# A change to a kernel

A Trainium2 kernel in raw Bass. Each change is traced through the code before it is run; then its result is given, and at the end why.

## The inputs

From the reference program:

~~~python
D_MODEL = 1024
BATCH = 1
SEQ = 1024
DEPTH = 1
DEC_BATCH = 8
DEC_SEQ = 8
PAST_LEN = 1024
PAGE_SIZE = 128
HEAD_DIM = 64
ATTN_GROUPS = ((128, 1), (512, 4), (2048, 16))
HEADS_PER_GROUP = 4
N_ATTN_HEADS = HEADS_PER_GROUP * len(ATTN_GROUPS)
ATTN_WIDTH = N_ATTN_HEADS * HEAD_DIM
ATTN_OUT_WIDTH = HEADS_PER_GROUP * HEAD_DIM
ROPE_THETA = 10000.0
SSD_D_INNER = D_MODEL
SSD_HEAD_DIM = 64
SSD_HEADS = SSD_D_INNER // SSD_HEAD_DIM
SSD_GROUPS = 2
SSD_HEADS_PER_GROUP = SSD_HEADS // SSD_GROUPS
SSD_STATE = 128
SSD_CONV = 4
SSD_CHUNK = 128
SSD_CONV_DIM = SSD_D_INNER + 2 * SSD_GROUPS * SSD_STATE
N_EXPERT_GROUPS = 4
EXPERTS_PER_GROUP = 8
N_EXPERTS = N_EXPERT_GROUPS * EXPERTS_PER_GROUP
TOP_K = 2
D_FF_EXPERT = 512
MOE_BLOCK = 128
NORM_EPS = 1e-6
IN_SPLITS = (ATTN_WIDTH, ATTN_WIDTH, ATTN_WIDTH, SSD_D_INNER, SSD_CONV_DIM, SSD_HEADS, D_MODEL, D_MODEL)
D_IN_PROJ = 6928
kernel_name = "hybrid_dilated_attn_ssd_hmoe_step"
~~~

The reference program's inputs, by name, type and shape:

~~~text
x_prompt: float32 [1, 1024, 1024]
x_sample: float32 [8, 8, 1024]
cache_kv_w128: float32 [1, 8, 128, 2, 4, 64]
cache_kv_w512: float32 [1, 8, 512, 2, 4, 64]
cache_kv_w2048: float32 [1, 8, 1024, 2, 4, 64]
state_conv: float32 [1, 8, 3, 1536]
state_ssm: float32 [1, 8, 16, 64, 128]
norm1_w: float32 [1, 1024]
w_in: float32 [1, 1024, 6928]
w_attn_br: float32 [1, 256, 1024]
w_ssd_br: float32 [1, 1024, 1024]
b_gate: float32 [1, 2, 1024]
w_out: float32 [1, 1024, 1024]
conv_w: float32 [1, 4, 1536]
conv_b: float32 [1, 1536]
dt_bias: float32 [1, 16]
A_log: float32 [1, 16]
D_skip: float32 [1, 16]
ssd_norm_w: float32 [1, 1024]
norm2_w: float32 [1, 1024]
w_router_coarse: float32 [1, 1024, 4]
b_router_coarse: float32 [1, 4]
w_router_fine: float32 [1, 1024, 32]
b_router_fine: float32 [1, 32]
w_expert_gate: float32 [1, 32, 1024, 512]
w_expert_up: float32 [1, 32, 1024, 512]
w_expert_down: float32 [1, 32, 512, 1024]
final_norm_w: float32 [1024]
~~~

## The kernel

This version passes the check below. Parts that the changes do not touch are left out, as marked.

~~~python
import concourse.bass as bass
from concourse import mybir
from contextlib import ExitStack, contextmanager
import numpy as np
f32 = mybir.dt.float32
bf16 = mybir.dt.bfloat16
f32r = mybir.dt.float32r
i32 = mybir.dt.int32
ALU = mybir.AluOpType
ACT = mybir.ActivationFunctionType
AX = mybir.AxisListType
ds = bass.ds
D = 1024
KT = D // 128
SEQ = 1024
NB, NT = 8, 8
SAMP = NB * NT
PAST = 1024
TILES = SEQ // 128 + 1
TOK = TILES * 128
HD = 64
HG = 4
GW = HG * HD
GROUPS = ((128, 1), (512, 4), (2048, 16))
AW = 3 * GW
DI = 1024
SH = 16
SN = 128
CONV = 4
XBC = DI + 4 * SN
ZOFF = 3 * AW
XOFF = ZOFF + DI
DTOFF = XOFF + XBC
GOFF = DTOFF + SH
NE = 32
FF = 512
NOVF = 16
# ... lines 38 to 40 left out
WCOL = 256
HIST = CONV - 1
TAIL = HIST * (1 + NB)
NCH = 384
# ... lines 45 to 47 left out
def one_pass(ap):
    return ap.bitcast(f32r)
def split(nc, dve, value, hi, lo):
    nc.vector.tensor_copy(one_pass(hi), value)
    dve.drain()
    nc.vector.tensor_tensor(one_pass(lo), value, hi, ALU.subtract)
    dve.drain()
def product(nc, out, pairs):
    n = len(pairs)
    for i, ((a_hi, a_lo), (b_hi, b_lo)) in enumerate(pairs):
        nc.tensor.matmul(out, one_pass(a_hi), one_pass(b_hi), start=(i == 0), stop=False)
        nc.tensor.matmul(out, one_pass(a_hi), one_pass(b_lo), start=False, stop=False)
# ... lines 60 to 72 stand in the diff
            return ctx.enter_context(nc.sbuf_tensor(f"a_{name}", shape, dt))
# ... lines 74 to 85 stand in the diff
        dtw = early[:, 7 * D + 512:7 * D + 512 + KT * SH].rearrange("p (k n) -> p k n", k=KT)
# ... lines 87 to 96 stand in the diff
        turned = ctx.enter_context(nc.psum_tensor("a_turned", [128, 2, KT, 128], f32))
# ... lines 98 to 113 stand in the diff
            return BLOCK_STEPS.index(i)
        def after_x(i):
            return i > 0 and PROJECT[i - 1][0] == "x"
        with nc.Block() as block:
            @block.sync
            def _(sp):
                def load_x(n):
                    if n >= 3:
# ... lines 122 to 150 stand in the diff
            def _(pool):
                nc.gpsimd.memset(xr[:, :, 0:HIST], 0.0).then_inc(s_zero, 1)
                for dst, src in ((dtw[:, :, :], w_in[:, :, DTOFF:DTOFF + SH]), (dt_bias[:, :], T["dt_bias"]),
                                 (conv_w[:, :, :], T["conv_w"]), (conv_b[:, :], T["conv_b"].rearrange("p a k -> p (a k)")),
                                 (a_log[:, :], T["A_log"])):
                    pool.dma_start(dst, src).then_inc(s_cw, 16)
                def move_cache(b):
                    for g, (window, _) in enumerate(GROUPS):
                        old = min(window, PAST)
                        keep = min(window, old + NT) - NT
                        pool.dma_start(T["s_kv"][g][0, b, 0:keep, :, :, :].rearrange("r a h d -> r (a h d)"),
                                       T["cache"][g][0, b, old - keep:old, :, :, :].rearrange("r a h d -> r (a h d)")
# ... lines 163 to 169 stand in the diff
                    if after_x(i):
                        for u in range(2):
                            n = 2 * PROJECT[i - 1][1] + u
                            pool.wait_ge(s_xt, n + 1)
                            pool.dma_start(T["xc_tm"][:, n * 128:(n + 1) * 128].rearrange("(t p) c -> p t c", p=128),
                                           xt[:, u, :, :]).then_inc(s_tst[u], 16)
                pool.dma_start(T["p_conv"][0, 0, :, :], tails[0:HIST, :]).then_inc(s_tst[0], 16)
                pool.dma_start(T["s_conv"][0].rearrange("b r c -> (b r) c"), tails[HIST:, :]).then_inc(s_tst[1], 16)
# ... lines 178 to 180 left out
            def _(dve):
                def scale_x(n):
# ... lines 183 to 186 left out
                    if n >= 3:
                        dve.wait_ge(s_turned, n - 2)
                    nc.vector.scalar_tensor_tensor(xn[:, u, :], x_in[:, u, :], ms[:, u, 1:2], w1b[:, :], ALU.mult, ALU.mult
                                                   ).then_inc(s_xn, 1)
                def low_x(n):
                    cols = slice(n * 128, (n + 1) * 128)
                    dve.wait_ge(s_xhi, n + 1)
# ... lines 194 to 206 stand in the diff
                    dve.drain()
                    nc.vector.tensor_scalar(da_cm, dt_cm[:, :], -1.0, None, ALU.mult)
                    dve.drain()
                    nc.vector.tensor_tensor(da_cm, dt_cm[:, :], da_cm, ALU.min).then_inc(s_dt, 1)
                    dve.wait_ge(s_dta, 2)
# ... lines 212 to 216 left out
                    for kind, dst in enumerate((T["dt_tm"], T["da_tm"])):
                        nc.vector.tensor_copy(dst[:, :, :], p_dt[:, kind * TILES * SH:(kind + 1) * TILES * SH].rearrange(
                            "p (t h) -> p t h", h=SH))
                    dve.drain()
                    nc.vector.memset(sums[:, :, REAL:], 0.0)
                    dve.drain()
                def convolve(n):
                    u = n % 2
                    dve.wait_ge(s_xr, n + 1)
                    dve.wait_ge(s_hist[u], (n // 2 + 1) * 16)
                    if n >= 2:
                        dve.wait_ge(s_cst[u], n // 2 * 16)
                        dve.wait_ge(s_pe, 3 * (n - 1))
                    sample = sums[:, u, SEQ:REAL].rearrange("p (b t) -> p b t", b=NB)
                    for k in range(CONV):
                        tap = conv_w[:, n, k:k + 1]
                        for dst, src in ((sums[:, u, 0:SEQ], xr[:, u, k:k + SEQ]), (sample, xs[:, u, :, k:k + NT])):
                            if k == 0:
                                last = nc.vector.tensor_scalar(dst, src, tap, conv_b[:, n:n + 1], ALU.mult, ALU.add)
                            else:
                                last = nc.vector.scalar_tensor_tensor(dst, src, tap, dst, ALU.mult, ALU.add)
                        if k < CONV - 1:
                            dve.drain()
                    last.then_inc(s_sums, 1)
                def take_turned(n):
                    u = n % 2
                    if n >= 2:
                        dve.wait_ge(s_tst[u], n // 2 * 16)
                    for f in range(3):
                        q = 3 * n + f
                        dve.wait_ge(s_pe, q + 1)
                        if f < 2:
                            nc.vector.tensor_copy(xt[:, u, 4 * f:4 * f + 4, :], pt[q % 2]).then_inc(s_ev, 1)
                        else:
                            nc.vector.tensor_copy(xt[:, u, 8, :], pt[q % 2][:, 0, :])
                            nc.vector.tensor_copy(tails[:, n * 128:(n + 1) * 128], pt[q % 2][0:TAIL, 1, :])
                            dve.drain()
                            dve.sem_inc(s_ev, 1)
                            dve.sem_inc(s_xt, 1)
# ... lines 256 to 258 left out
                split_block(0)
# ... lines 260 to 263 left out
                        scale_x(n + 2)
                dve.wait_ge(s_cw, 80)
                split(nc, dve, dtw[:, :, :], dtw_hi[:, :, :], dtw_lo[:, :, :])
                dve.sem_inc(s_dtw, 1)
                split_block(1)
# ... lines 269 to 285 stand in the diff
                    u = n % 3
                    act.wait_ge(s_x[u], (n // 3 + 1) * 16)
                    nc.scalar.activation(junk, x_in[:, u, :], ACT.Square, accum_out=ms[:, u, 0:1])
                    act.drain()
                    nc.scalar.activation(ms[:, u, 1:2], ms[:, u, 0:1], ACT.Sqrt, bias=eps[:, :], scale=1.0 / D).then_inc(s_std, 1)
                def high_x(n):
# ... lines 292 to 304 stand in the diff
                        q = FIRST_UNIT[i] + c
                        act.wait_ge(s_acc, q + 1)
                        nc.scalar.copy(dt_cm[:, c * NCH:(c + 1) * NCH], acc[q % NACC][0:SH, 0:NCH]).then_inc(s_out, 1)
                    act.drain()
                    act.sem_inc(s_dta, 1)
                def step_sizes_log():
                    act.wait_ge(s_cw, 80)
                    nc.scalar.activation(a_log[:, :], a_log[:, :], ACT.Exp)
                    act.wait_ge(s_dt, 1)
                    nc.scalar.activation(da_cm, da_cm, ACT.Exp)
                    act.drain()
                    nc.scalar.activation(da_cm, da_cm, ACT.Ln, bias=1.0)
                    act.drain()
                    act.sem_inc(s_dta, 1)
                def take_x(i, n):
                    u = n % 2
                    if n >= 2:
                        act.wait_ge(s_sums, n - 1)
                    for c, (t0, m) in enumerate(CHUNKS):
                        q = FIRST_UNIT[i] + len(CHUNKS) * u + c
                        act.wait_ge(s_acc, q + 1)
                        src, m = acc[q % NACC], min(m, SEQ - t0)
                        last = nc.scalar.copy(xr[:, u, HIST + t0:HIST + t0 + m], src[:, 0:m])
                        if c == len(CHUNKS) - 1:
                            new = src[:, m:m + SAMP].rearrange("p (b t) -> p b t", b=NB)
                            nc.scalar.copy(xs[:, u, :, HIST:], new)
                            if n >= 2:
                                act.wait_ge(s_pe, 3 * (n - 1))
                            nc.scalar.copy(tail[:, u, 0:HIST], src[:, m - HIST:m])
                            last = nc.scalar.copy(tail[:, u, HIST:].rearrange("p (b t) -> p b t", b=NB), new[:, :, NT - HIST:])
                        last.then_inc(s_out, 1)
                    act.drain()
                    act.sem_inc(s_xr, 1)
                def silu(n):
                    u = n % 2
                    act.wait_ge(s_sums, n + 1)
                    nc.scalar.activation(sums[:, u, :], sums[:, u, :], ACT.Silu).then_inc(s_xc, 1)
                    act.wait_ge(s_xc, n + 1)
                    act.dma_start(T["xc_cm"][n * 128:(n + 1) * 128, :], sums[:, u, :]).then_inc(s_cst[u], 16)
                act.wait_ge(s_row, 1)
                nc.scalar.copy(w1t[:, :], acc[0][0:KT, 0:128]).then_inc(s_row_bc, 1)
# ... lines 346 to 348 left out
                nc.scalar.copy(w1b[:, :], turned[:, 0, :, :].rearrange("p a b -> p (a b)")).then_inc(s_row_bc, 1)
# ... lines 350 to 352 left out
                    if n + 2 < TILES:
                        squares(n + 2)
                    if n >= 1:
                        store_tm(0, 0, n - 1)
                store_tm(0, 0, TILES - 1)
# ... lines 358 to 373 stand in the diff
                    act.wait_ge(s_cst[u], N_XB * 16)
            @block.tensor
            def _(pe):
                def turn(n):
                    pe.wait_ge(s_xn, n + 1)
                    if n >= 2:
                        pe.wait_ge(s_xlo, n - 1)
                    for k in range(KT):
                        last = nc.tensor.transpose(turned[:, n % 2, k, :], xn[:, n % 3, k * 128:(k + 1) * 128], ident[:, :])
                    last.then_inc(s_turned, 1)
                def free_acc(q):
                    if q >= NACC:
# ... lines 386 to 399 stand in the diff
                                                      for k in range(KT)]).then_inc(s_acc, 1)
                def turn_convolved(n):
                    u = n % 2
                    pe.wait_ge(s_xc, n + 1)
                    for f in range(3):
                        q = 3 * n + f
                        if q >= 2:
                            pe.wait_ge(s_ev, q - 1)
                        for t in range(4 * f, min(4 * f + 4, TILES)):
                            last = nc.tensor.transpose(pt[q % 2][:, t % 4, :], sums[:, u, t * 128:(t + 1) * 128], ident[:, :])
                        if f == 2:
                            last = nc.tensor.transpose(pt[q % 2][0:TAIL, 1, :], tail[:, u, :], ident[:, :])
                        last.then_inc(s_pe, 1)
                def turn_step_sizes():
                    pe.wait_ge(s_dt, 2)
                    for t in range(TILES):
                        for kind, src in ((0, dt_cm[:, :]), (1, da_cm)):
                            off = (kind * TILES + t) * SH
                            last = nc.tensor.transpose(p_dt[:, off:off + SH], src[:, t * 128:(t + 1) * 128], ident[0:SH, 0:SH])
                    last.then_inc(s_dtp, 1)
                pe.wait_ge(s_const, 32)
                nc.tensor.transpose(acc[0][0:KT, 0:128], w1c[:, :], ident[:, :]).then_inc(s_row, 1)
# ... lines 422 to 428 left out
                pe.wait_ge(s_split, 1)
# ... lines 430 to 434 left out
                for i, (kind, p) in enumerate(PROJECT):
                    if i == 0:
                        continue
                    if kind == "d":
                        pe.wait_ge(s_dtw, 1)
                        for c in range(3):
                            q, cols = FIRST_UNIT[i] + c, slice(c * NCH, (c + 1) * NCH)
# ... lines 442 to 459 stand in the diff
    return T["w_in"][0].rearrange("(k p) n -> p k n", p=128)[:, :, GOFF + n * 128:GOFF + n * 128 + 128]
def first_gate(T):
    return T["spare"].rearrange("p (k n) -> p k n", k=KT)
def first_z(T):
    return T["h0"][:, :, :, :].rearrange("p j b n -> p (j b n)")[:, 6144:8192].rearrange("p (k n) -> p k n", k=KT)
AHEAD_C, AHEAD_D, AHEAD_E, AHEAD_H, AHEAD_I = 16, 32, 48, 48 + 64, 48 + 64 + 16
class GateTiles:
    def __init__(self, nc, T, sem, ctx, tag, first, ahead, shared):
        def sb(name, shape):
            return ctx.enter_context(nc.sbuf_tensor(f"{tag}_{name}", shape, f32))
        self.nc, self.T, self.first, self.ahead = nc, T, first, ahead
        self.hi, self.lo = (sb(n, [128, 2, KT, 128]) for n in ("gate_w_hi", "gate_w_lo"))
        spare = first_gate(T)
        own = sb("gate_w", [128, 1 if shared else 2, KT, 128])
        self.raw = [spare, *(own[:, 0 if n % 2 and shared else n % 2, :, :] if n % 2 or not shared else spare
                             for n in range(1, GATE_TILES))]
        self.out = sb("gate_out", [128, len(CHUNKS), NCH])
        self.bias = sb("gate_bias", [128, 2 * KT])
        self.acc = [ctx.enter_context(nc.psum_tensor(f"{tag}_gate_acc{i}", [128, 512], f32)) for i in range(2)]
        self.s_w = [sem(f"{tag}_gate_w{u}") for u in range(2)]
        self.s_bias, self.s_split, self.s_acc, self.s_out = (sem(f"{tag}_gate_{n}") for n in ("bias", "split", "acc", "out"))
        self.s_stored = [sem(f"{tag}_gate_st{c}") for c in range(len(CHUNKS))]
    def load_bias(self, sp):
        sp.dma_start(self.bias[:, :], self.T["b_gate"].rearrange("p a k -> p (a k)")).then_inc(self.s_bias, 16)
    def load(self, sp, n):
        if n >= GATE_TILES:
            return
        if n >= 2:
            sp.wait_ge(self.s_split, n - 1)
        sp.dma_start(self.raw[n], gate_columns(self.T, self.first + n)).then_inc(self.s_w[n % 2], 16)
    def split(self, dve, n):
# ... lines 491 to 494 left out
        else:
            dve.wait_ge(self.s_w[n % 2], (n + 1) // 2 * 16)
        if n >= 2:
            dve.wait_ge(self.s_acc, len(CHUNKS) * (n - 1))
        hi, lo, raw = self.hi[:, n % 2, :, :], self.lo[:, n % 2, :, :], self.raw[n]
        if n == 0:
            self.nc.vector.memset(self.out[:, len(CHUNKS) - 1, :], 0.0)
        self.nc.vector.tensor_copy(one_pass(hi), raw)
        dve.drain()
        self.nc.vector.tensor_tensor(one_pass(lo), raw, hi, ALU.subtract).then_inc(self.s_split, 1)
    def multiply(self, pe, n, pieces):
        for p in pieces:
            c, part = divmod(p, len(PIECES))
            i, (t0, m) = n * len(CHUNKS) + c, CHUNKS[c]
            out = self.acc[i % 2][:, 0:m]
            if part == 0:
                pe.wait_ge(self.s_split, n + 1)
                if i >= 2:
                    pe.wait_ge(self.s_out, i - 1)
            for k in range(*PIECES[part]):
                w_hi, w_lo = (x[:, n % 2, k, :] for x in (self.hi, self.lo))
                x_hi, x_lo = (self.T[x][:, k, t0:t0 + m] for x in ("x_hi", "x_lo"))
                self.nc.tensor.matmul(out, one_pass(w_hi), one_pass(x_hi), start=(k == 0), stop=False)
                self.nc.tensor.matmul(out, one_pass(w_hi), one_pass(x_lo), start=False, stop=False)
                last = self.nc.tensor.matmul(out, one_pass(w_lo), one_pass(x_hi), start=False, stop=(k == KT - 1))
            if part == len(PIECES) - 1:
                last.then_inc(self.s_acc, 1)
    def store(self, act, n, c):
        i, m = n * len(CHUNKS) + c, CHUNKS[c][1]
        if i == 0:
            act.wait_ge(self.s_bias, 16)
        act.wait_ge(self.s_acc, i + 1)
        if n >= 1:
            act.wait_ge(self.s_stored[c], n * 16)
        self.nc.scalar.activation(self.out[:, c, 0:m], self.acc[i % 2][:, 0:m], ACT.Identity,
                                  bias=self.bias[:, self.first + n:self.first + n + 1]).then_inc(self.s_out, 1)
        act.wait_ge(self.s_out, i + 1)
# ... lines 532 to 536 left out
def phase_attention_prompt(nc, T, sem):
    with ExitStack() as ctx:
        def sb(name, shape, dt=f32):
            return ctx.enter_context(nc.sbuf_tensor(name, shape, dt))
        def pb(name, shape):
            return ctx.enter_context(nc.psum_tensor(name, shape, f32))
# ... lines 543 to 552 left out
        early = T["h0"][:, :, :, :].rearrange("p j b n -> p (j b n)")
        S = early[:, 0:3072].rearrange("p (g h k) -> p g h k", g=3, h=HG)
# ... lines 555 to 586 left out
        with nc.Block() as block:
            @block.sync
            def _(sp):
# ... lines 590 to 596 left out
                def work(t, u, j, more=True):
# ... lines 598 to 602 left out
                    for g in range(3):
                        for p0, n, r in rows(g, j, u):
                            c0 = 2 * AW + g * GW
                            sp.dma_start(v[p0:p0 + n, u, g, :], T["u_tm"][r, c0:c0 + GW]).then_inc(s_v[u][g], 16)
# ... lines 607 to 700 left out
            def _(act):
                for k in range(len(CHUNKS)):
                    gates.store(act, 0, k)
                for t in range(8):
# ... lines 705 to 728 left out
                    for g in range(3):
                        act.wait_ge(s_o, t * 3 + (g + 1))
                        nc.scalar.copy(out[:, u, g, 0:GW], p_o[:, 0:GW]).then_inc(s_oe, 1)
# ... lines 732 to 745 left out
            def _(pe):
# ... lines 747 to 764 left out
                def outputs(t, u, j, g, more):
# ... lines 766 to 784 left out
                    slots = (u,) if not wide else ((0, 1))
# ... lines 786 to 812 left out
class ZBlocks:
    def __init__(self, nc, T, sem, ctx, tag, raw):
        def sb(name, shape):
            return ctx.enter_context(nc.sbuf_tensor(f"{tag}_{name}", shape, f32))
        self.nc, self.T, self.raw = nc, T, raw
        self.hi, self.lo = (sb(n, [128, 2, KT, WCOL]) for n in ("z_w_hi", "z_w_lo"))
        self.out = sb("z_out", [128, 4, WCOL])
        self.acc = [ctx.enter_context(nc.psum_tensor(f"{tag}_z_acc{i}", [128, 512], f32)) for i in range(2)]
        self.s_w, self.s_split, self.s_acc, self.s_out = (sem(f"{tag}_z_{n}") for n in ("w", "split", "acc", "out"))
        self.s_stored = [sem(f"{tag}_z_st{i}") for i in range(4)]
    def load(self, sp, b):
        if b >= 1:
            sp.wait_ge(self.s_split, b + 1)
        k = slice(KT // 2 if b == 0 else 0, KT)
        sp.dma_start(self.raw[:, k, :], z_columns(self.T, b)[:, k, :]).then_inc(self.s_w, 16)
    def split(self, dve, b):
        for a, (k0, k1) in enumerate(Z_HALVES if b == 0 else ((0, KT),)):
            if b == 0 and a == 0:
                dve.wait_ge(self.T["s_ahead"], AHEAD_D)
            else:
                dve.wait_ge(self.s_w, (b + 1) * 16)
            if b >= 2:
                dve.wait_ge(self.s_acc, TILES * (b - 1))
            hi, lo = (x[:, b % 2, k0:k1, :] for x in (self.hi, self.lo))
            self.nc.vector.tensor_copy(one_pass(hi), self.raw[:, k0:k1, :])
            dve.drain()
            self.nc.vector.tensor_tensor(one_pass(lo), self.raw[:, k0:k1, :], hi, ALU.subtract).then_inc(self.s_split, 1)
    def multiply(self, pe, h):
# ... lines 841 to 843 left out
        if m == 0 and b == 0:
            pe.wait_ge(self.s_split, part + 1)
        if part == 0:
            if m == 0 and b >= 1:
                pe.wait_ge(self.s_split, b + 2)
            if i >= 2:
                pe.wait_ge(self.s_out, i - 1)
        for k in range(*Z_HALVES[part]):
            x_hi, x_lo = (self.T[x][:, k, rows] for x in ("x_hi", "x_lo"))
            w_hi, w_lo = (x[:, b % 2, k, :] for x in (self.hi, self.lo))
# ... lines 854 to 870 left out
def phase_attention_sample(nc, T, sem):
    with ExitStack() as ctx:
        def sb(name, shape, dt=f32):
            return ctx.enter_context(nc.sbuf_tensor(f"d_{name}", shape, dt))
        def pb(name, shape):
            return ctx.enter_context(nc.psum_tensor(f"d_{name}", shape, f32))
        def sm(name):
            return sem(f"d_{name}")
        CT = 9
        HB = NB // 2
        UNITS_K = 2 * CT
        NR, NK = 6, 3
# ... lines 883 to 890 left out
        early = T["h0"][:, :, :, :].rearrange("p j b n -> p (j b n)")
        raw = early[:, 0:NR * HB * GW].rearrange("p (s j c) -> p s j c", s=NR, j=HB)
# ... lines 893 to 906 left out
        s_top, s_wt, s_joined, s_turned, s_taken = (sm(n) for n in ("top", "wt", "joined", "turned", "taken"))
# ... lines 908 to 913 left out
        def place(c):
            return (0, 0) if c == 0 else (1 + (c - 1) // 4, (c - 1) % 4)
# ... lines 916 to 1066 left out
                    nc.vector.tensor_copy(T["ya_T"][:, :, t * 128:(t + 1) * 128], p_join[:, :, :]).then_inc(s_taken, 1)
# ... lines 1068 to 1294 left out
class DecayRows:
    def __init__(self, nc, sem, ctx, tag):
        def sb(name, shape, dt=bf16):
            return ctx.enter_context(nc.sbuf_tensor(f"{tag}_{name}", shape, dt))
# ... lines 1299 to 1322 left out
def phase_ssd_prompt(nc, T, sem):
    with ExitStack() as ctx:
        def sb(name, shape, dt=f32):
            return ctx.enter_context(nc.sbuf_tensor(f"e_{name}", shape, dt))
        def pb(name, shape):
            return ctx.enter_context(nc.psum_tensor(f"e_{name}", shape, f32))
        def sm(name):
            return sem(f"e_{name}")
# ... lines 1331 to 1360 left out
        s_x, s_xd, s_yd, s_yfree, s_st, s_ste, s_y, s_ho, s_hp, s_h0 = (
            sm(n) for n in ("x", "xd", "yd", "yfree", "st", "ste", "y", "ho", "hp", "h0"))
        s_out = [sm(f"out{u}") for u in range(2)]
# ... lines 1364 to 1372 left out
        with nc.Block() as block:
# ... lines 1374 to 1444 left out
            def _(dve):
                def sums(n):
# ... lines 1447 to 1655 left out
def phase_ssd_sample(nc, T, sem):
    with ExitStack() as ctx:
        def sb(name, shape, dt=f32):
            return ctx.enter_context(nc.sbuf_tensor(f"f_{name}", shape, dt))
        def pb(name, shape):
            return ctx.enter_context(nc.psum_tensor(f"f_{name}", shape, f32))
        def sm(name):
            return sem(f"f_{name}")
# ... lines 1664 to 1695 left out
        s_x, s_const, s_cols, s_z, s_zero = (sm(n) for n in ("x", "const", "cols", "z", "zero"))
# ... lines 1697 to 1699 left out
        s_B, s_C, s_yd, s_yo, s_y, s_st, s_h, s_hs, s_out = (
# ... lines 1701 to 1709 left out
        moved = T["s_ssm"][0].rearrange("b (j a) c n -> j (a c) b n", a=2)
# ... lines 1711 to 1903 left out
def phase_merge(nc, T, sem):
    with ExitStack() as ctx:
        def sb(name, shape, dt=f32):
            return ctx.enter_context(nc.sbuf_tensor(f"h_{name}", shape, dt))
        def sm(name):
            return sem(f"h_{name}")
        KA = GW // 128
# ... lines 1911 to 1914 left out
        w_hi, w_lo = sb("w_hi", [128, 2, KA + KT, 128]), sb("w_lo", [128, 2, KA + KT, 128])
# ... lines 1916 to 1920 left out
        s_in, s_w = [sm(f"in{u}") for u in range(4)], sm("w")
        s_sig = [sm(f"sig{i}") for i in range(3)]
        s_rms, s_rec, s_na, s_yh, s_wn, s_wh = (sm(n) for n in ("rms", "rec", "na", "yh", "wn", "wh"))
        s_n, s_t, s_hi, s_lo, s_ya, s_split, s_mm, s_ev, s_open, s_merged = (
# ... lines 1925 to 1934 left out
        with nc.Block() as block:
            @block.sync
            def _(sp):
# ... lines 1938 to 1941 left out
                def load_weights(j):
                    cols = slice(256 * j, 256 * j + 256)
# ... lines 1944 to 1972 left out
            def _(dve):
# ... lines 1974 to 2000 left out
                def attention(c):
                    t0, m = CHUNKS[c]
                    cols = slice(t0, t0 + m)
# ... lines 2004 to 2043 left out
            def _(act):
# ... lines 2045 to 2054 left out
                def attention_high(c):
                    cols = slice(CHUNKS[c][0], CHUNKS[c][0] + CHUNKS[c][1])
# ... lines 2057 to 2082 left out
            def _(pe):
# ... lines 2084 to 2096 left out
                def products(n, c):
                    u, q = n % 2, n * NC + c
                    t0, m = CHUNKS[c]
                    cols = slice(t0, t0 + m)
# ... lines 2101 to 2121 left out
def phase_out_router(nc, T, sem):
    with ExitStack() as ctx:
        def sb(name, shape, dt=f32):
            return ctx.enter_context(nc.sbuf_tensor(f"i_{name}", shape, dt))
        def sm(name):
            return sem(f"i_{name}")
        NR, NQ, QCOL, FIRST = 36, 4, D // 4, 3
# ... lines 2129 to 2139 left out
        s_x, s_st, s_hn_st = ([sm(f"{n}{u}") for u in range(3)] for n in ("x", "st", "hs"))
# ... lines 2141 to 2145 left out
        with nc.Block() as block:
# ... lines 2147 to 2171 left out
            def _(dve):
                nc.vector.memset(eps[:, :], EPS).then_inc(s_eps, 1)
                def split_m(t):
                    if t >= 3:
                        dve.wait_ge(s_mm, t - 2)
                    hi, lo = m_hi[:, :, t % 3, :], m_lo[:, :, t % 3, :]
# ... lines 2178 to 2222 left out
            def _(act):
# ... lines 2224 to 2238 left out
                def take_turned(n):
                    u = n % 3
                    act.wait_ge(s_n, n + 1)
                    act.dma_start(T["hn"][tile(n), :], hn[:, u, :]).then_inc(s_hn_st[u], 16)
                    for half in range(2):
                        act.wait_ge(s_t, 2 * n + half + 1)
                        nc.scalar.copy(hnT[:, 4 * half:4 * half + 4, :], p_t[:, :, :]).then_inc(s_te, 1)
# ... lines 2246 to 2325 left out
class ExpertBuffers:
    def __init__(self, nc, ctx, tag, n, weights):
        def sb(name, shape, dt=f32):
            return ctx.enter_context(nc.sbuf_tensor(f"{tag}_{name}", shape, dt))
        def pb(name, shape):
            return ctx.enter_context(nc.psum_tensor(f"{tag}_{name}", shape, f32))
# ... lines 2332 to 2343 left out
NRAW = 4
EARLY, AT_ONCE, LISTS = 6, 3, 4
WEIGHT = KT * FF
GATE, UP, DOWN = 0, 1, 2
WEIGHT_ORDER = [(GATE, 0), (UP, 0)] + [x for n in range(1, NE) for x in ((GATE, n), (UP, n), (DOWN, n - 1))] + [(DOWN, NE - 1)]
WEIGHT_PLACE = {x: c for c, x in enumerate(WEIGHT_ORDER)}
def expert_weight(T, c):
    kind, e = WEIGHT_ORDER[c]
    return T[("w_expert_gate", "w_expert_up", "w_expert_down")[kind]][0, e].rearrange("(p k) n -> p (k n)", p=128)
ROWS_IN_SLOT = WEIGHT // D
def last_rows(T, t, m):
    slot = (3 * NE - NRAW + t // ROWS_IN_SLOT) % NRAW
    return T["expert_raw"][:, slot, :].rearrange("p (t c) -> p t c", c=D)[:, t % ROWS_IN_SLOT:t % ROWS_IN_SLOT + m, :]
def phase_experts(nc, T, sem):
    with ExitStack() as ctx:
        def sb(name, shape, dt=f32):
            return ctx.enter_context(nc.sbuf_tensor(f"k_{name}", shape, dt))
        def pb(name, shape):
            return ctx.enter_context(nc.psum_tensor(f"k_{name}", shape, f32))
        def sm(name):
            return sem(f"k_{name}")
        raw = T["expert_raw"]
        KF = FF // 128
        w_hi, w_lo = sb("w_hi", [128, 3, WEIGHT]), sb("w_lo", [128, 3, WEIGHT])
        ident, ids = sb("ident", [128, 128]), sb("ids", [128, 2], i32)
        rows = sb("rows", [128, 2, D])
        x_hi, x_lo = sb("x_hi", [128, 2, KT, 128]), sb("x_lo", [128, 2, KT, 128])
# ... lines 2371 to 2376 left out
        before, upto, ones, iota = (raw[:, NRAW - 1, 128 * i:128 * (i + 1)] for i in range(4))
# ... lines 2378 to 2406 left out
        s_id, s_row, s_out = ([sm(f"{n}{u}") for u in range(2)] for n in ("id", "row", "out"))
# ... lines 2408 to 2413 left out
        with nc.Block() as block:
# ... lines 2415 to 2482 left out
            def _(act):
# ... lines 2484 to 2492 left out
                def silu(n):
                    act.wait_ge(s_gate, n + 1)
                    if n > 0:
                        act.wait_ge(s_hid, n)
                    nc.scalar.activation(act_g[:, :], p_g[n % 2][:, :], ACT.Silu).then_inc(s_silu, 1)
# ... lines 2498 to 2535 left out
            def _(dve):
# ... lines 2537 to 2601 left out
                def early(n):
# ... lines 2603 to 2640 left out
                        nc.vector.tensor_copy(T["slots"][:, :, k], slotf[:, k, :])
# ... lines 2642 to 2692 left out
            def _(pe):
                def turn(n):
# ... lines 2695 to 2697 left out
                    cols = rows[:, n % 2, :].rearrange("p (a k) -> p k a", k=KT)
# ... lines 2699 to 2701 left out
                def weighted(acc, kind, xs, k0, k1, width, c0):
                    pairs = []
                    for k in range(k0, k1):
                        cols = slice(k * width + c0, k * width + c0 + 512)
# ... lines 2706 to 2720 left out
                def turn_hidden(n):
# ... lines 2722 to 2724 left out
                    cols = hid[:, :].rearrange("p (a k) -> p k a", k=KF)
# ... lines 2726 to 2775 left out
def phase_overflow(nc, T, sem):
    with ExitStack() as ctx:
        B = ExpertBuffers(nc, ctx, "l", 1, ExpertWeights(nc, ctx, "l", 1))
        table = ctx.enter_context(nc.sbuf_tensor("l_table", [1, NOVF + 1], i32))
        def sm(name):
            return sem(f"l_{name}")
        s_seen = sm("seen")
        s_tab, s_id, s_row, s_w, s_xt, s_xe, s_gu, s_silu, s_hid, s_ht, s_hte, s_down, s_out, s_done = (
# ... lines 2784 to 2791 left out
        def blocks(eng, body):
            eng.wait_ge(s_tab, 32)
            count = eng.value_load(table[0:1, NOVF:NOVF + 1], min_val=0, max_val=NOVF)
            with eng.If(0 < count):
                with eng.Fori(0, NOVF) as k:
                    with eng.If(k < count):
                        body(k)
# ... lines 2799 to 2866 left out
def phase_combine(nc, T, sem):
    with ExitStack() as ctx:
        def sb(name, shape, dt=f32):
            return ctx.enter_context(nc.sbuf_tensor(f"m_{name}", shape, dt))
        def sm(name):
            return sem(f"m_{name}")
# ... lines 2873 to 3060 left out
def kernel(**inputs):
# ... lines 3062 to 3082 left out
    T = {}
    for name, a in arrays.items():
        kind = "ExternalInput"
        T[name.split("_", 1)[1]] = nc.dram_tensor(name, a.shape, _mybir.dt.from_np(a.dtype), kind=kind).ap()
    outs = output_shapes()
    for name, shape in outs:
        T[name] = nc.dram_tensor(f"out_{name}", shape, _mybir.dt.float32, kind="ExternalOutput").ap()
# ... lines 3090 to 3094 left out
~~~

## The check

Each version is built for the chip and then run in the instruction-level simulator with its race detector on. The run must end, and the outputs must be finite and agree with the reference within bounds. A version can fail by a data race, a semaphore race, a deadlock, NaN or inf, wrong values, a read of memory that it has not written, or a refusal by the build. The simulator fills memory that was never written with NaN and refuses most reads of bytes that still belong to an earlier tile.

## Change 1, to the kernel above

~~~diff
--- before.py
+++ after.py
@@ -60,13 +60,14 @@
         last = nc.tensor.matmul(out, one_pass(a_lo), one_pass(b_hi), start=False, stop=(i == n - 1))
     return last
 N_TM, N_XB = ZOFF // WCOL, XBC // WCOL
-PROJECT = ([("t", 0), ("d", 0), ("t", 1)] + [x for p in range(N_XB) for x in (("x", p), ("t", p + 2))]
-           + [("t", n) for n in range(N_XB + 2, N_TM)])
+PROJECT = [("t", 0), ("d", 0), ("x", 0), ("x", 1), ("x", 2), ("p", 1), ("x", 3), ("p", 3), ("x", 4), ("p", 5), ("x", 5), ("p", 7)]
 CHUNKS = [(0, 384), (384, 384), (768, 320)]
 REAL = SEQ + SAMP
-UNITS = {"t": TILES, "x": 2 * len(CHUNKS), "d": 3}
+UNITS = {"t": TILES, "p": TILES, "x": 2 * len(CHUNKS), "d": 3}
 FIRST_UNIT = [sum(UNITS[kind] for kind, _ in PROJECT[:i]) for i in range(len(PROJECT) + 1)]
-BLOCK_STEPS = [i for i, (kind, _) in enumerate(PROJECT) if kind != "d"]
+BLOCK_STEPS = [i for i, (kind, _) in enumerate(PROJECT) for _ in range({"d": 0, "p": 2}.get(kind, 1))]
+BLOCK_SLOTS = [0, 1, 0, 2, 0, 1, 2, 0, 1, 2, 0, 1, 2, 0, 1]
+BLOCK_RAW = [0, 0] + [1 + b % 3 for b in range(2, 15)]
 def phase_project(nc, T, sem):
     with ExitStack() as ctx:
         def sb(name, shape, dt=f32):
@@ -74,12 +75,14 @@
         def sm(name):
             return sem(f"a_{name}")
         NX = XBC // 128
-        NACC, NST = 4, 6
+        NACC, NST = 4, 3
         w_in = T["w_in"][0].rearrange("(k p) n -> p k n", p=128)
         x_hi, x_lo = T["x_hi"], T["x_lo"]
         early = T["h0"][:, :, :, :].rearrange("p j b n -> p (j b n)")
         x_in, xn = (early[:, i * 3 * D:(i + 1) * 3 * D].rearrange("p (u d) -> p u d", u=3) for i in range(2))
-        w, w_hi, w_lo = (sb(n, [128, 2, KT * WCOL]) for n in ("w", "w_hi", "w_lo"))
+        w = sb("w", [128, KT * WCOL])
+        w_hi, w_lo = (sb(n, [128, KT, 2, WCOL]) for n in ("w_hi", "w_lo"))
+        third_hi, third_lo = (sb(n, [128, KT, WCOL]) for n in ("third_hi", "third_lo"))
         ident, eps = T["eye"], sb("eps", [128, 1])
         w1c, w1t, w1b = sb("w1c", [128, KT]), sb("w1t", [KT, 128]), T["spare"]
         conv_w, conv_b = sb("conv_w", [128, NX, CONV]), sb("conv_b", [128, NX])
@@ -87,10 +90,10 @@
         dtw_hi, dtw_lo = (sb(n, [128, KT, SH]) for n in ("dtw_hi", "dtw_lo"))
         dt_bias, a_log, neg_a, dt_cm = sb("dt_bias", [SH, 1]), sb("a_log", [SH, 1]), sb("neg_a", [SH, 1]), sb("dt_cm", [SH, TOK])
         ms = sb("ms", [128, 3, 2])
-        o_tm = early[:, 6 * D:6 * D + NST * WCOL].rearrange("p (i n) -> p i n", i=NST)
+        o_tm = early[:, 6 * D:6 * D + NST * 2 * WCOL].rearrange("p (i n) -> p i n", i=NST)
         xr, xs = sb("xr", [128, 2, HIST + SEQ]), sb("xs", [128, 2, NB, HIST + NT])
         tail, tails = sb("tail", [128, 2, TAIL]), sb("tails", [TAIL, XBC])
-        sums, xt = sb("sums", [128, 2, TOK]), sb("xt", [128, 2, TILES, 128])
+        sums, xt = sb("sums", [128, 2, TOK]), T["ya_T"][:, :, :].rearrange("p j (t n) -> p j t n", n=128)
         da_cm = sums[0:SH, 1, :]
         junk = sums[:, 0, 0:D]
         acc = [ctx.enter_context(nc.psum_tensor(f"a_acc{i}", [128, 512], f32)) for i in range(NACC)]
@@ -98,16 +101,28 @@
         pt = [turned[:, i, 0:4, :] for i in range(2)]
         p_dt = turned[:, 1, 4:8, :].rearrange("p a b -> p (a b)")
         s_const, s_cw, s_eps, s_row, s_row_bc = sm("const"), sm("cw"), sm("eps"), sm("rowt"), sm("rowbc")
-        s_x, s_w = [sm(f"x{u}") for u in range(3)], [sm(f"w{u}") for u in range(2)]
+        s_x, s_w = [sm(f"x{u}") for u in range(3)], [sm(f"w{u}") for u in range(4)]
         s_std, s_xn, s_turned, s_xhi, s_xlo = (sm(n) for n in ("std", "xn", "turned", "xhi", "xlo"))
         s_split, s_acc, s_out, s_dtw, s_dt, s_dta, s_dtp, s_dte = (
             sm(n) for n in ("split", "acc", "out", "dtw", "dt", "dta", "dtp", "dte"))
         s_st = [sm(f"st{i}") for i in range(NST)]
         s_hist, s_cst, s_tst = ([sm(f"{n}{i}") for i in range(2)] for n in ("hist", "cst", "tst"))
         s_zero, s_xr, s_sums, s_xc, s_pe, s_ev, s_xt = (sm(n) for n in ("zero", "xr", "sums", "xc", "pe", "ev", "xt"))
-        n_tiles_stored = N_TM * TILES
-        def block_cols(kind, n):
-            return {"t": n * WCOL, "x": XOFF + n * WCOL}[kind]
+        n_tiles_stored = (1 + (N_TM - 1) // 2) * TILES
+        def raw_place(b):
+            i = BLOCK_RAW[b] - 1
+            return tm(early[:, i * KT * WCOL:(i + 1) * KT * WCOL] if i >= 0 else w)
+        def place(x, s):
+            if s == 2:
+                return (third_hi, third_lo)[x][:, :, :]
+            return (w_hi, w_lo)[x][:, :, s, :]
+        def blocks(i):
+            return [b for b, j in enumerate(BLOCK_STEPS) if j == i]
+        def last_in(slots, b):
+            return max([a for a in range(b) if slots[a] == slots[b]], default=None)
+        def block_cols(b):
+            kind, n = PROJECT[BLOCK_STEPS[b]]
+            return XOFF + n * WCOL if kind == "x" else (n + b - BLOCK_STEPS.index(BLOCK_STEPS[b])) * WCOL
         def tm(w):
             return w.rearrange("p (k n) -> p k n", n=WCOL)
         def block_of(i):
@@ -122,29 +137,34 @@
                         sp.wait_ge(s_xn, n - 2)
                     sp.dma_start(x_in[:, n % 3, :], T["x_all"][n * 128:(n + 1) * 128, :]).then_inc(s_x[n % 3], 16)
                 def load_w(b):
-                    if b >= 2:
-                        sp.wait_ge(s_split, b - 1)
-                    kind, n = PROJECT[BLOCK_STEPS[b]]
-                    c = block_cols(kind, n)
-                    sp.dma_start(tm(w[:, b % 2, :]), w_in[:, :, c:c + WCOL]).then_inc(s_w[b % 2], 16)
+                    a = last_in(BLOCK_RAW, b)
+                    if a is not None:
+                        sp.wait_ge(s_split, a + 1)
+                    else:
+                        sp.wait_ge(s_turned, TILES)
+                    c = block_cols(b)
+                    sp.dma_start(raw_place(b), w_in[:, :, c:c + WCOL]).then_inc(s_w[BLOCK_RAW[b]], 16)
+                def load_history(p):
+                    for u in range(2):
+                        n = 2 * p + u
+                        if n >= 2:
+                            sp.wait_ge(s_sums, n - 1)
+                        sp.dma_start(xs[:, u, :, 0:HIST], T["state_conv"][n * 128:(n + 1) * 128, :, :]).then_inc(s_hist[u], 16)
                 load_x(0)
                 sp.dma_start(ident[:, :], T["ident"]).then_inc(s_const, 16)
                 sp.dma_start(w1c[:, :], T["norm1_w"].rearrange("p a k -> p (a k)")).then_inc(s_const, 16)
                 load_w(0)
                 load_x(1)
                 load_x(2)
-                load_w(1)
                 for n in range(3, TILES):
                     load_x(n)
+                load_history(0)
+                load_w(1)
                 for b in range(2, len(BLOCK_STEPS)):
                     load_w(b)
                     kind, p = PROJECT[BLOCK_STEPS[b]]
                     if kind == "x":
-                        for u in range(2):
-                            n = 2 * p + u
-                            if n >= 2:
-                                sp.wait_ge(s_sums, n - 1)
-                            sp.dma_start(xs[:, u, :, 0:HIST], T["state_conv"][n * 128:(n + 1) * 128, :, :]).then_inc(s_hist[u], 16)
+                        load_history(p)
                 sp.wait_ge(s_xn, TILES)
                 sp.dma_start(first_gate(T), gate_columns(T, 0)).then_inc(T["s_ahead"], 16)
             @block.gpsimd
@@ -163,7 +183,7 @@
                                        ).then_inc(T["s_cache"], 16)
                 moved = 0
                 for i, (kind, p) in enumerate(PROJECT):
-                    if kind == "t" and i > 0 and moved < NB:
+                    if i >= 2 and moved < NB:
                         pool.wait_ge(s_split, block_of(i))
                         move_cache(moved)
                         moved += 1
@@ -194,13 +214,14 @@
                     nc.vector.tensor_tensor(one_pass(x_lo[:, :, cols]), turned[:, n % 2, :, :], x_hi[:, :, cols], ALU.subtract
                                             ).then_inc(s_xlo, 1)
                 def split_block(b):
-                    dve.wait_ge(s_w[b % 2], (b // 2 + 1) * 16)
-                    if b >= 2:
-                        dve.wait_ge(s_acc, FIRST_UNIT[BLOCK_STEPS[b - 2] + 1])
-                    nc.vector.tensor_copy(one_pass(w_hi[:, b % 2, :]), w[:, b % 2, :])
-                    dve.drain()
-                    nc.vector.tensor_tensor(one_pass(w_lo[:, b % 2, :]), w[:, b % 2, :], w_hi[:, b % 2, :], ALU.subtract
-                                            ).then_inc(s_split, 1)
+                    a = last_in(BLOCK_SLOTS, b)
+                    dve.wait_ge(s_w[BLOCK_RAW[b]], (BLOCK_RAW[:b].count(BLOCK_RAW[b]) + 1) * 16)
+                    if a is not None:
+                        dve.wait_ge(s_acc, FIRST_UNIT[BLOCK_STEPS[a] + 1])
+                    raw, hi, lo = raw_place(b), place(0, BLOCK_SLOTS[b]), place(1, BLOCK_SLOTS[b])
+                    nc.vector.tensor_copy(one_pass(hi), raw)
+                    dve.drain()
+                    nc.vector.tensor_tensor(one_pass(lo), raw, hi, ALU.subtract).then_inc(s_split, 1)
                 def step_sizes():
                     dve.wait_ge(s_dta, 1)
                     nc.vector.tensor_scalar(dt_cm[:, :], dt_cm[:, :], dt_bias[:, :], None, ALU.add)
@@ -269,17 +290,16 @@
                 for i, (kind, p) in enumerate(PROJECT):
                     if i == 0 or kind == "d":
                         continue
-                    if block_of(i) + 1 < len(BLOCK_STEPS):
-                        split_block(block_of(i) + 1)
+                    for b in blocks(i + 1):
+                        split_block(b)
                     if i == 2:
                         step_sizes()
                         dve.wait_ge(s_zero, 1)
-                    if kind == "x":
-                        convolve(2 * p)
-                        convolve(2 * p + 1)
-                    if after_x(i):
-                        take_turned(2 * PROJECT[i - 1][1])
-                        take_turned(2 * PROJECT[i - 1][1] + 1)
+                    for u in range(2):
+                        if after_x(i):
+                            take_turned(2 * PROJECT[i - 1][1] + u)
+                        if kind == "x":
+                            convolve(2 * p + u)
             @block.scalar
             def _(act):
                 def squares(n):
@@ -292,13 +312,14 @@
                     act.wait_ge(s_turned, n + 1)
                     nc.scalar.copy(one_pass(x_hi[:, :, n * 128:(n + 1) * 128]), turned[:, n % 2, :, :]).then_inc(s_xhi, 1)
                 def store_tm(i, n, m):
-                    q, j = FIRST_UNIT[i] + m, n * TILES + m
+                    q, j = FIRST_UNIT[i] + m, (n + 1) // 2 * TILES + m
+                    width = 2 * WCOL if n else WCOL
                     act.wait_ge(s_acc, q + 1)
                     if j >= NST:
                         act.wait_ge(s_st[j % NST], j // NST * 16)
-                    nc.scalar.copy(o_tm[:, j % NST, :], acc[q % NACC][:, 0:WCOL]).then_inc(s_out, 1)
+                    nc.scalar.copy(o_tm[:, j % NST, 0:width], acc[q % NACC][:, 0:width]).then_inc(s_out, 1)
                     act.wait_ge(s_out, q + 1)
-                    act.dma_start(T["u_tm"][m * 128:(m + 1) * 128, n * WCOL:(n + 1) * WCOL], o_tm[:, j % NST, :]
+                    act.dma_start(T["u_tm"][m * 128:(m + 1) * 128, n * WCOL:n * WCOL + width], o_tm[:, j % NST, 0:width]
                                   ).then_inc(s_st[j % NST], 16)
                 def step_sizes_in(i):
                     for c in range(3):
@@ -358,16 +379,18 @@
                 for i, (kind, p) in enumerate(PROJECT):
                     if kind == "d":
                         step_sizes_in(i)
-                    elif kind == "t" and i > 0:
+                    elif kind == "p":
                         for m in range(TILES):
                             store_tm(i, p, m)
-                            if i == 2 and m == 0:
-                                step_sizes_log()
-                            if after_x(i) and m in (0, 3):
-                                silu(2 * PROJECT[i - 1][1] + m // 3)
+                            if after_x(i) and m in (0, 2):
+                                silu(2 * PROJECT[i - 1][1] + m // 2)
                     elif kind == "x":
-                        take_x(i, 2 * p)
-                        take_x(i, 2 * p + 1)
+                        if i == 2:
+                            step_sizes_log()
+                        for u in range(2):
+                            if after_x(i):
+                                silu(2 * PROJECT[i - 1][1] + u)
+                            take_x(i, 2 * p + u)
                 for i in range(NST):
                     act.wait_ge(s_st[i], len(range(i, n_tiles_stored, NST)) * 16)
                 for u in range(2):
@@ -386,14 +409,14 @@
                         pe.wait_ge(s_out, q - NACC + 1)
                     return acc[q % NACC]
                 def unit_tm(i, m):
-                    slot, q = block_of(i) % 2, FIRST_UNIT[i] + m
-                    hi, lo = tm(w_hi[:, slot, :]), tm(w_lo[:, slot, :])
+                    count, q = len(blocks(i)), FIRST_UNIT[i] + m
                     cols = slice(m * 128, (m + 1) * 128)
-                    product(nc, free_acc(q)[:, 0:WCOL], [((x_hi[:, k, cols], x_lo[:, k, cols]), (hi[:, k, :], lo[:, k, :]))
-                                                         for k in range(KT)]).then_inc(s_acc, 1)
+                    hi, lo = (x[:, :, :, :].rearrange("p k s n -> p k (s n)")[:, :, 0:count * WCOL] for x in (w_hi, w_lo))
+                    product(nc, free_acc(q)[:, 0:count * WCOL], [((x_hi[:, k, cols], x_lo[:, k, cols]), (hi[:, k, :], lo[:, k, :]))
+                                                                 for k in range(KT)]).then_inc(s_acc, 1)
                 def unit_cm(i, u, c):
-                    slot, q = block_of(i) % 2, FIRST_UNIT[i] + len(CHUNKS) * u + c
-                    hi, lo = (tm(x[:, slot, :])[:, :, u * 128:(u + 1) * 128] for x in (w_hi, w_lo))
+                    slot, q = BLOCK_SLOTS[block_of(i)], FIRST_UNIT[i] + len(CHUNKS) * u + c
+                    hi, lo = (place(x, slot)[:, :, u * 128:(u + 1) * 128] for x in (0, 1))
                     t0, m = CHUNKS[c]
                     cols = slice(t0, t0 + m)
                     product(nc, free_acc(q)[:, 0:m], [((hi[:, k, :], lo[:, k, :]), (x_hi[:, k, cols], x_lo[:, k, cols]))
@@ -442,18 +465,20 @@
                             product(nc, free_acc(q)[0:SH, 0:NCH], [((dtw_hi[:, k, :], dtw_lo[:, k, :]), (x_hi[:, k, cols], x_lo[:, k, cols]))
                                                                    for k in range(KT)]).then_inc(s_acc, 1)
                         continue
-                    pe.wait_ge(s_split, block_of(i) + 1)
-                    if kind == "t":
+                    pe.wait_ge(s_split, blocks(i)[-1] + 1)
+                    if kind == "p":
                         for m in range(TILES):
                             unit_tm(i, m)
-                            if i == 2 and m == 4:
-                                turn_step_sizes()
-                            if after_x(i) and m in (2, 6):
+                            if after_x(i) and m in (1, 4):
                                 turn_convolved(2 * PROJECT[i - 1][1] + m // 4)
                     else:
                         for u in range(2):
                             for c in range(len(CHUNKS)):
                                 unit_cm(i, u, c)
+                            if i == 2 and u == 0:
+                                turn_step_sizes()
+                            if after_x(i):
+                                turn_convolved(2 * PROJECT[i - 1][1] + u)
 GATE_TILES = 8
 PIECES = ((0, 3), (3, 6), (6, KT))
 def gate_columns(T, n):
~~~

### Trace

1. The diff, in order.
- Schedule constants: `PROJECT` becomes 12 steps with a new kind "p" (two 256-column blocks at once). `BLOCK_STEPS`, `BLOCK_SLOTS` and `BLOCK_RAW` are per-block tables.
- Buffers: `w` is one block; `w_hi`/`w_lo` are [128, KT, 2, 256]; `third_hi`/`third_lo` are new; `NST` goes from 6 to 3; `o_tm` rows are 512 wide; `xt` moves onto `T["ya_T"]`.
- Semaphores and helpers: `s_w` grows to four; `raw_place`, `place`, `blocks`, `last_in` and a one-argument `block_cols` are added; `n_tiles_stored` changes.
- sync: `load_w` has new waits on `s_split` or `s_turned`; `load_history` is split out; `load_w(1)` moves later.
- gpsimd: the condition for `move_cache`.
- vector: `split_block` and the main loop's order.
- scalar: `store_tm` width, the places of `silu` and `step_sizes_log`.
- tensor: `unit_tm`, `unit_cm`, the main loop.

2. Tables. N_TM = 2304/256 = 9 and N_XB = 1536/256 = 6. Token-major blocks are 0 from "t", then (1,2), (3,4), (5,6), (7,8) from the four "p" steps: all nine. The x steps cover 0 to 5. `BLOCK_STEPS` is [0, 2, 3, 4, 5, 5, 6, 7, 7, 8, 9, 9, 10, 11, 11], 15 entries, matching `BLOCK_SLOTS`. `BLOCK_RAW` is [0, 0, 3, 1, 2, 3, 1, 2, 3, 1, 2, 3, 1, 2, 3], also 15. Every "p" pair has slots 0 and 1 in that order. For b = 5 `block_cols` gives (1 + 5 - 4) * 256 = 512, which is right.

3. Space. Weights before: 3 * 2 * 2048 * 4 = 49152 bytes per partition. After: 8192 + 2 * 16384 + 2 * 8192 = 57344. The separate `xt` of 2 * 9 * 128 * 4 = 9216 bytes goes away, so the phase shrinks by 1024. A "p" unit writes 512 fp32 columns, one 2 KiB PSUM bank; the Trainium skill allows exactly that per matmul.

4. Overlays in `early`. Raw slots 1 to 3 cover columns 0 to 6144, the space of `x_in` and `xn` (6 * 1024). `o_tm` covers 6144 to 7680 and `dtw` starts at 7 * 1024 + 512 = 7680, so they do not overlap. Raw slots 1 to 3 therefore need all tiles of `x_in` and `xn` finished before the load. The line `sp.wait_ge(s_turned, TILES)` serves that: `turn(8)` is the last reader of `xn`, and a finished turn follows the scaling that read `x_in`.

5. Does that wait apply only to raw slots 1 to 3? The code is `a = last_in(BLOCK_RAW, b)`, then `if a is not None: sp.wait_ge(s_split, a + 1)`, `else: sp.wait_ge(s_turned, TILES)`. Values: b = 1 gives a = 0, wait on s_split 1. b = 2 (raw 3), b = 3 (raw 1) and b = 4 (raw 2) give None, wait s_turned 9. b = 5 gives a = 2. For b = 0 the list over `range(0)` is empty, `default=None` applies, and the wait on `s_turned` at 9 is issued too, although block 0 goes to `w`, which overlaps nothing in `early`.

6. Where does `load_w(0)` stand on the sync queue? The order is `load_x(0)`, two constant loads, `load_w(0)`, `load_x(1)`, `load_x(2)`, then `load_x(n)` for 3 to 8. The old `load_w` waited only for b >= 2, so block 0 passed at once. Now the queue stops on s_turned >= 9 with one x tile issued.

7. Can `s_turned` reach 9 without the later loads? Its increment is `last.then_inc(s_turned, 1)` in `turn(n)`, one per tile, behind `pe.wait_ge(s_xn, n + 1)`. `s_xn` is raised by `scale_x(n)`, which uses `ms[:, u, 1:2]` from `squares(n)`; `squares` holds `act.wait_ge(s_x[u], (n // 3 + 1) * 16)`. For n = 1 that is s_x[1] >= 16, incremented only by `load_x(1)`, `load_x(4)` and `load_x(7)`, which all stand behind the blocked wait. So tile 0 can be turned and s_turned reaches 1; tile 1 never arrives. The initial weight-row transposes signal `s_row`, and the printed lines give no other increment of `s_turned`. Parts of the scalar, vector and tensor startup are left out, but the printed `load_x` on the sync queue is the only issuer of `x_in` shown.

8. Could some other engine release it? `split_block(0)` waits s_w[0] >= 16, also behind the blocked wait. gpsimd does not load x. The cycle is sync waiting on the tensor engine, that on vector, that on scalar's statistics, and those on sync's own later DMA. Each sequencer runs its own stream in order, so the later loads cannot overtake.

9. Remaining places, briefly. `load_history(0)` precedes `load_w(1)` and the loop from b = 2 does the others, so all six histories are loaded once. `split_block(4)` waits for s_acc at FIRST_UNIT[4], the end of the last user of slot 0 (b = 2, step 3); `split_block(5)` looks back to b = 1, whose step 2 ends earlier. `split_block(3)` has no earlier user of slot 2. No circularity there.

10. `store_tm` indices: n = 1, 3, 5, 7 give j bases 9, 18, 27, 36, with 45 tiles in all, and `n_tiles_stored` = (1 + 4) * 9 = 45. The final waits are 15 stores per slot, 240 each. The widths 256 and 512 match the "t" and "p" units.

11. Step 2's order: scalar runs `step_sizes_log` before `take_x(2, 0)`; tensor issues the three u = 0 units at q = 12 to 14, then `turn_step_sizes`. Freeing q = 12 to 14 needs outputs up to q = 10, taken by `step_sizes_in`. Vector runs `step_sizes` before `convolve(0)`, so `da_cm` in `sums[:, 1]` is used ahead of `convolve(1)`. The middle step 3 pairs `silu(0)`, `turn_convolved(0)` and `take_turned(0)` consistently.

12. Weighing: the tables, widths and slot reuse agree. `tm(w)` rearranges the tensor handle itself; a build refusal there cannot be shown from the printed lines. The wait in `load_w(0)` is met at the very start, on every schedule, and holds the queue that must supply the tiles it waits for. The forecast is a hang with s_turned stuck at 1.

Verdict before the run: it deadlocks (chance of passing: 3 in 100).

### Result

The version deadlocked.

~~~text
DeadlockException: Deadlock detected!
simulate(): machine quiescent with 24 timeline(s) still parked — deadlock:
  core 0 I-1185: parked on SemWait { wait: SyncWait { sync_type: semaphore, id: 116, ant_name: Some("a_xn"), wait_mode: sem_ge_imm, wait_value: Some(2), wait_reg: None }, receive_overhead_ns: 29 }
  core 0 I-132: parked on SemWait { wait: SyncWait { sync_type: semaphore, id: 120, ant_name: Some("a_split"), wait_mode: sem_ge_imm, wait_value: Some(1), wait_reg: None }, receive_overhead_ns: 8 }
  core 0 I-200: parked on SemWait { wait: SyncWait { sync_type: semaphore, id: 111, ant_name: Some("a_w0"), wait_mode: sem_ge_imm, wait_value: Some(16), wait_reg: None }, receive_overhead_ns: 7 }
  core 0 I-56: parked on SemWait { wait: SyncWait { sync_type: semaphore, id: 117, ant_name: Some("a_turned"), wait_mode: sem_ge_imm, wait_value: Some(9), wait_reg: None }, receive_overhead_ns: 0 }
[cut]
~~~

## Trying a fix

Steps 5 to 7 found it: `a_turned` parked at 9 is sync in `load_w(0)`; `a_w0` at 16, `a_split` at 1 and `a_xn` at 2 wait behind it. The message is cut. Only raw slots 1 to 3 overlay `x_in` and `xn`; block 0 must skip that wait.

~~~diff
--- before.py
+++ after.py
@@ -141,5 +141,5 @@
                     if a is not None:
                         sp.wait_ge(s_split, a + 1)
-                    else:
+                    elif BLOCK_RAW[b] > 0:
                         sp.wait_ge(s_turned, TILES)
                     c = block_cols(b)
~~~

Block 0 loads into `w` at once, so the remaining `load_x` calls follow and `s_turned` can reach 9. Blocks 2, 3 and 4 keep the wait that protects the overlay. Counts, buffers and space stay the same. The remaining risk is a fault the early hang hid: the interleaved weight slots, `xt` on `T["ya_T"]`, or a left-out startup line. The printed waits, followed to step 11, show no second cycle, so a pass is likely. Chance of passing: 86 in 100.

The patched version passed the check.

The run confirms that exempting block 0 ends the deadlock and that the interleaved weight slots and the moved `xt` pass the check; the patched version was not run on a chip. The patch cures the fault. It adds no order and gives up none of the change: blocks 2, 3 and 4 keep the wait on `s_turned`. The printed lines show no other place with the same slip.

## Why change 1 failed

The rule comes from the code: a wait on one queue must not stand before work of that same queue that it needs, here the later `load_x` calls. In the kernel before the change, `if b >= 2:` let block 0 load at once. The Trainium skill's overview gives each engine its own instruction stream, and its page on debugging hangs names unsatisfiable waits as a cause, so a chip would hang too; not run.

The trace in hindsight. The forecast was right. Steps 5 to 7 decided it.

Two steps are inexact. Step 8 closes the cycle with vector waiting on scalar's statistics. In the printed lines only `split_block` waits on this phase's `s_w`, so the parked `a_w0` puts vector in `split_block(0)`, waiting directly on block 0's DMA.

Step 11 says `Freeing q = 12 to 14 needs outputs up to q = 10`. `free_acc(q)` waits for `s_out` at q - 4 + 1, so q = 14 needs 11 outputs, the last of them unit 10; that part holds. But `taken by step_sizes_in` is incomplete: that covers units 9 to 11, while units 0 to 8 come from `store_tm` of step 0.

Step 12's doubt about `tm(w)` on a bare handle is settled: the program was built and simulated, and the patched version passes with it. Step 7 noted left-out startup lines; the parked `a_xn` agrees with its conclusion that tile 1 never arrives.

To carry over. When a load helper's wait is rewritten around "previous user of this slot", evaluate it for every block that has none, the first one included, and check whether the fallback wait needs work queued later on the same engine.
